# Transformer layer: convolution, dense feed-forward, biased attention, routed experts

A Trainium2 kernel in raw Bass, and a series of changes to it. Each change is traced through the code, then its result is given.

One NeuronCore program runs four hand-synchronised engine streams: the sync engine loads weights into a ring of four slabs, the scalar engine writes each slab's high part to `w_hi`, the vector engine writes the remainder to `w_lo`, and the tensor engine forms three products per block. `raw_in`, `hi_done`, `lo_done` and `slab_used` pass each slab around the ring. The last stage runs one job per expert, eight in all, plus `n_over` overflow jobs, each with seven gate/up chunks and fourteen down slabs. PSUM holds `acc` and `tb`, four 2 KiB banks each. In a chunk, `eg_mm`, `e_silu`, `eu_mm`, `e_act`, `et_tr`, `et_hi` and `et_lo` order the gate product, the Silu, the up product, the multiply and the transposes, and `sum_done` counts the jobs' additions into `x`.

## The inputs

The reference program's inputs, by name, type and shape:

~~~text
x: float32 [1, 256, 1024]
rel_bias: float32 [32, 48]
conv_norm: float32 [1, 1024]
conv_w_in: float32 [1, 1024, 2048]
conv_b_in: float32 [1, 2048]
conv_dw_w: float32 [1, 31, 1024]
conv_dw_b: float32 [1, 1024]
conv_ln_g: float32 [1, 1024]
conv_ln_b: float32 [1, 1024]
conv_w_out: float32 [1, 1024, 1024]
conv_b_out: float32 [1, 1024]
kv_norm: float32 [1024]
w_kv: float32 [1024, 6144]
k_norm: float32 [3, 64]
attn_norm: float32 [1, 1024]
w_q: float32 [1, 1024, 3072]
q_norm: float32 [1, 3, 64]
w_o: float32 [1, 1024, 1024]
ffn_norm: float32 [2, 1024]
ffn_w_gate: float32 [1, 1024, 2752]
ffn_w_up: float32 [1, 1024, 2752]
ffn_w_down: float32 [1, 2752, 1024]
moe_router: float32 [1, 1024, 8]
moe_w_gate: float32 [1, 8, 1024, 3584]
moe_w_up: float32 [1, 8, 1024, 3584]
moe_w_down: float32 [1, 8, 3584, 1024]
~~~

## The kernel

This version passes the check below. Parts that the changes do not touch are left out, as marked.

~~~python
from contextlib import ExitStack
import math
import numpy as np
import concourse.bass as bass
from concourse import mybir
P = 128
D = 1024
SEQ = 256
NB = SEQ // P
KC = D // P
CONV = 31
HEADS = 16
DH = 64
GROUPS = ((128, 1), (512, 4), (2048, 16))
NG = len(GROUPS)
QW = NG * HEADS * DH
BUCKETS = 32
MAX_DISTANCE = 2048
FF = 2752
FF_COLS = 344
FF_CHUNKS = FF // FF_COLS
FF_KC = -(-FF // P)
FF_TAIL = FF - (FF_KC - 1) * P
NE = 8
FE = 3584
FE_CHUNKS = FE // 512
FE_KC = FE // P
EPS = 1e-6
NEG = -1e30
RING = 4
SLAB = 2048
BW = 384
COPIES = 64
S_WIN = 0
S_WOUT = S_WIN + 8
S_FFN = S_WOUT + 4
S_DOWN = S_FFN + 4 * FF_CHUNKS
S_KVQ = S_DOWN + FF_KC // 2
S_WO = S_KVQ + 2 * 18
S_END = S_WO + 4
BASE = [(S_END - s + RING - 1) // RING for s in range(RING)]
PER_JOB = [11, 11, 10, 10]
MAX_JOBS = NE + 4
def host_constants():
    ident = np.eye(P, dtype=np.float32)
    before = np.triu(np.ones((P, P), np.float32), 1)
    iota = np.tile(np.arange(P, dtype=np.float32), (P, 1))
# ... lines 48 to 64 left out
def build(nc, a, out):
    f32, f32r, u32 = mybir.dt.float32, mybir.dt.float32r, mybir.dt.uint32
    i32 = mybir.dt.int32
    ALU, ACT, AX = mybir.AluOpType, mybir.ActivationFunctionType, mybir.AxisListType
    scratch_bias = nc.dram_tensor("bias_rows", (COPIES, HEADS, NG, BW), f32).ap()
    with ExitStack() as ctx:
        def sb(name, shape, dt=f32, where=ctx):
            return where.enter_context(nc.sbuf_tensor("sb_" + name, shape, dt))
        def sem(name):
            return ctx.enter_context(nc.semaphore(name))
# ... lines 75 to 86 left out
        def phase():
            return ExitStack()
# ... lines 89 to 156 left out
        acc = ctx.enter_context(nc.psum_tensor("acc", [P, 4, 512], f32))
        tb = ctx.enter_context(nc.psum_tensor("tb", [P, 4, 512], f32))
# ... lines 159 to 164 left out
        tables_in = sem("tables_in")
        cols_tr, cols_done, gains_done = sem("cols_tr"), sem("cols_done"), sem("gains_done")
        bias_mm, bias_rows, bias_out = sem("bias_mm"), sem("bias_rows"), sem("bias_out")
        sq_done, ms_done, sd_done, z_done = sem("sq_done"), sem("ms_done"), sem("sd_done"), sem("z_done")
# ... lines 169 to 185 left out
        gather_mm, xs_hi_done, xs_lo_done = sem("gather_mm"), sem("xs_hi_done"), sem("xs_lo_done")
        eg_mm, eu_mm, e_silu, e_act = sem("eg_mm"), sem("eu_mm"), sem("e_silu"), sem("e_act")
        et_tr, et_hi, et_lo = sem("et_tr"), sem("et_hi"), sem("et_lo")
        put_tr, put_t_done = sem("put_tr"), sem("put_t_done")
        y_mm, y_done, sc_mm, sum_done = sem("y_mm"), sem("y_done"), sem("sc_mm"), sem("sum_done")
        out_done = sem("out_done")
        C_DWB, C_CN, C_LG, C_LB, C_KVN, C_AN, C_F0 = range(CONV, CONV + 7)
        NCOL = CONV + 7
        def slab_view(t, s, k, n):
            return t[:, s, 0:k * n].rearrange("p (k n) -> p k n", k=k)
        def w_src(w, k0, k, c0, n):
            return w[k0 * P:(k0 + k) * P, c0:c0 + n].rearrange("(k p) n -> p k n", p=P)
# ... lines 198 to 221 left out
        def job_loops(eng, body, after_routing):
            with eng.Fori(0, NE) as j:
                body(j, j)
            eng.wait_ge(rt_done, 1)
            n_over = eng.value_load(n_over_ap, min_val=0, max_val=3)
            with eng.If(n_over > 0):
                with eng.Fori(0, n_over) as k:
                    body(k + NE, k)
        block = ctx.enter_context(nc.Block())
        def use_bytes(s, use):
            i = S_DOWN + FF_KC // 2 - 1
            if isinstance(use, int):
                extra = 16 if (s == i % RING and use >= i // RING) else 0
                return 16 * (use + 1) + extra
            return use * 16 + (16 + (16 if s == i % RING else 0))
        @block.sync
        def _(sp):
# ... lines 239 to 252 left out
            def load(i):
                s, use = i % RING, i // RING
                src, k, n = slabs[i]
                if use:
                    sp.wait_ge(lo_done[s], use)
                if src is None:
                    w = a["ffn_w_down"][0]
                    k0 = FF_KC - 2
                    sp.dma_start(raw[:, s, 0:D], w[k0 * P:(k0 + 1) * P, :]).then_inc(raw_in[s], 16)
                    sp.dma_start(raw[0:FF_TAIL, s, D:2 * D], w[(k0 + 1) * P:FF, :]).then_inc(raw_in[s], 16)
                else:
                    sp.dma_start(slab_view(raw, s, k, n), src).then_inc(raw_in[s], 16)
# ... lines 265 to 277 left out
            def load_bias(h):
                if h >= 2:
                    sp.wait_ge(at_max, 2 * (h - 1))
                for top_row in range(0, P, COPIES):
                    src = bass.AP(scratch_bias.tensor, h * NG * BW + P - 1 - top_row,
                                  [[HEADS * NG * BW - 1, COPIES], [BW, NG], [1, SEQ]])
                    sp.dma_start(bias_t[top_row:top_row + COPIES, h % 2, :, :], src).then_inc(bias_t_in[h % 2], 16)
# ... lines 285 to 297 left out
            def load_expert_slab(s, use, src, k, n):
                sp.wait_ge(lo_done[s], use)
                sp.dma_start(slab_view(raw, s, k, n), src).then_inc(raw_in[s], 16)
            for h in range(10, HEADS):
                load_bias(h)
            sp.wait_ge(res_done, 7)
            sp.dma_start(gain_row[:, :], a["ffn_norm"][1:2].to_broadcast([P, D])).then_inc(tables_in, 16)
            sp.dma_start(router[:, :, :], a["moe_router"][0].rearrange("(k p) e -> p k e", p=P)).then_inc(tables_in, 16)
            sp.dma_start(iota[:, :], a["c_iota"]).then_inc(tables_in, 16)
            sp.dma_start(before[:, :], a["c_before"]).then_inc(tables_in, 16)
            def job(j, expert):
                wg, wu, wd = (a[n][0, bass.ds(expert, 1)].rearrange("o k n -> (o k) n") for n in ("moe_w_gate", "moe_w_up", "moe_w_down"))
                with sp.Fori(0, FE_CHUNKS) as c:
                    for q, (w, kh) in enumerate(((wg, 0), (wg, 1), (wu, 0), (wu, 1))):
                        s = q
                        load_expert_slab(s, BASE[s] + j * PER_JOB[s] + c,
                                         w[kh * 512:(kh + 1) * 512, bass.ds(c * 512, 512)].rearrange("(k p) n -> p k n", p=P), 4, 512)
                for d in range(FE_KC // 2):
                    s = d % RING
                    load_expert_slab(s, j * PER_JOB[s] + (BASE[s] + FE_CHUNKS + d // RING), wd[2 * d * P:(2 * d + 2) * P, :].rearrange("(k p) n -> p k n", p=P), 2, D)
            with sp.Fori(0, NE) as j:
                job(j, j)
            sp.wait_ge(rt_done, 1)
            n_over = sp.value_load(over_i[0:1, 4:5], min_val=0, max_val=3)
            with sp.If(n_over > 0):
                with sp.Fori(0, n_over) as k:
                    expert = sp.value_load(over_i[0:1, bass.ds(k, 1)], min_val=0, max_val=NE - 1)
                    job(k + NE, expert)
            sp.wait_ge(sum_done, n_over + NE)
            sp.dma_start(out[0].rearrange("(b p) d -> p b d", p=P), x[:, :, :]).then_inc(out_done, 16)
            sp.wait_ge(out_done, 16)
        E_CONV_IN, E_CONV_OUT, E_FFN, E_KV, E_Q, E_KV2, E_Q2, E_O = range(8)
        nu = HEADS
        @block.tensor
        def _(pe):
            def transpose(o, i):
                n = i.shape[0]
                return nc.tensor.transpose(o, i, ident[0:n, 0:n])
            def three(o, hi_x, lo_x, hi_w, lo_w, start, stop):
                nc.tensor.matmul(o, hi_x, hi_w, start=start, stop=False)
                nc.tensor.matmul(o, hi_x, lo_w, start=False, stop=False)
                return nc.tensor.matmul(o, lo_x, hi_w, start=False, stop=stop)
            def slab_mm(i, k0, k, n, first, last, outs, xh=xt_hi, xl=xt_lo, rows=None):
                s, use = i % RING, i // RING
                pe.wait_ge(lo_done[s], use + 1)
                wh, wl = slab_view(w_hi, s, k, n), slab_view(w_lo, s, k, n)
                for kk in range(k):
                    r = slice(0, P if rows is None else rows[kk])
                    for tok, col, o in outs:
                        ins = three(o, xh[r, k0 + kk, tok], xl[r, k0 + kk, tok], wh[r, kk, col], wl[r, kk, col],
                                    first and kk == 0, last and kk == k - 1)
                ins.then_inc(slab_used[s], 1)
                return ins
            def blocks(bank, n):
                return [(slice(P * b, P * b + P), slice(0, n), acc[:, bank + b, 0:n]) for b in range(NB)]
            def to_xt(event, src):
                if event:
                    pe.wait_ge(xt_lo_done, 4 * event)
                pe.wait_ge(z_done, event + 1)
                for pair in range(4):
                    for kk in range(2):
                        for b in range(NB):
                            k = 2 * pair + kk
                            ins = transpose(tb[:, pair, kk * SEQ + b * P:kk * SEQ + b * P + P], src[:, b, k * P:k * P + P])
                    ins.then_inc(xt_tr, 1)
            pe.wait_ge(consts_in, 16)
            pe.wait_ge(rows_in, 16 * 12)
            for k in range(KC):
                transpose(acc[:, 0, k * 40:k * 40 + NCOL], vec_rows[0:NCOL, k * P:k * P + P])
            transpose(acc[:, 1, 0:2 * NG], kq_rows[0:2 * NG, :]).then_inc(cols_tr, 1)
            to_xt(E_CONV_IN, z)
            pe.wait_ge(xt_lo_done, 4)
            pe.wait_ge(cols_done, 1)
            pe.wait_ge(gains_done, 1)
            pe.wait_ge(bias_in, 32)
            pe.wait_ge(pad_done, 2)
            for c in range(2):
                if c:
                    pe.wait_ge(glu_u, c)
                for half in range(2):
                    for b in range(NB):
                        nc.tensor.matmul(acc[:, 2 * half + b, :], ones_row[0:1, :],
                                         bin_row[0:1, half * D + c * 512:half * D + c * 512 + 512], start=True, stop=False)
                    for kh in range(2):
                        ins = slab_mm(S_WIN + 4 * c + 2 * half + kh, 4 * kh, 4, 512, False, kh == 1, blocks(2 * half, 512))
                pe.wait_ge(slab_used[(S_WIN + 4 * c + 3) % RING], (S_WIN + 4 * c + 3) // RING + 1)
                pe.sem_inc(glu_mm, 1)
                pe.wait_ge(glu_u, c + 1)
                for pair in range(2):
                    for kk in range(2):
                        for b in range(NB):
                            k = 4 * c + 2 * pair + kk
                            ins = transpose(tb[:, 2 * c + pair, kk * SEQ + b * P:kk * SEQ + b * P + P], u_tok[:, b, k * P:k * P + P])
                    ins.then_inc(glu_tr, 1)
            pe.wait_ge(tables_in, 48)
            for g in range(NG):
                ins = nc.tensor.matmul(acc[0:HEADS, g, 0:BW], rel_sb[:, g * HEADS:(g + 1) * HEADS], hot_sb[:, g, :],
                                       start=True, stop=True)
            ins.then_inc(bias_mm, 1)
            pe.wait_ge(bias_rows, 1)
            pe.wait_ge(conv_done, CONV * KC)
# ... lines 399 to 403 left out
            to_xt(E_CONV_OUT, z)
            def residual_product(s0, event, n0, bias_row=None):
                pe.wait_ge(xt_lo_done, 4 * (event + 1))
                for c in range(2):
                    if bias_row is not None:
                        for b in range(NB):
                            nc.tensor.matmul(acc[:, 2 * c + b, :], ones_row[0:1, :], bias_row[0:1, c * 512:c * 512 + 512],
                                             start=True, stop=False)
                    for kh in range(2):
                        ins = slab_mm(s0 + 2 * c + kh, 4 * kh, 4, 512, bias_row is None and kh == 0, kh == 1, blocks(2 * c, 512))
                    i = s0 + 2 * c + 1
                    pe.wait_ge(slab_used[i % RING], i // RING + 1)
                    pe.sem_inc(res_mm, 1)
            residual_product(S_WOUT, E_CONV_OUT, 0, bout_row)
            pe.wait_ge(res_done, 2)
            to_xt(E_FFN, z_b)
            pe.wait_ge(xt_lo_done, 4 * (E_FFN + 1))
            for c in range(FF_CHUNKS):
# ... lines 422 to 426 left out
                pe.wait_ge(slab_used[(i + 1) % RING], (i + 1) // RING + 1)
                pe.sem_inc(ffg_mm, 1)
                if c:
                    pe.wait_ge(ff_act, c)
                for kh in range(2):
                    slab_mm(i + 2 + kh, 4 * kh, 4, FF_COLS, kh == 0, kh == 1, blocks(2, FF_COLS))
                pe.wait_ge(slab_used[(i + 3) % RING], (i + 3) // RING + 1)
                pe.sem_inc(ffu_mm, 1)
            pe.wait_ge(ff_act, FF_CHUNKS)
            def ff_transposes(d):
                if d >= 4:
                    pe.wait_ge(fft_lo, d - 3)
                for kk in range(2):
                    k = 2 * d + kk
                    n = min(P, FF - k * P)
                    for b in range(NB):
                        ins = transpose(tb[0:n, d % 4, kk * SEQ + b * P:kk * SEQ + b * P + P], act_ff[:, b, k * P:k * P + n])
                ins.then_inc(fft_tr, 1)
# ... lines 445 to 455 left out
            pe.wait_ge(slab_used[i % RING], i // RING + 1)
            pe.sem_inc(res_mm, 2)
            pe.wait_ge(res_done, 4)
            def head_transposes(half, m):
                n = 6 * half + (m if m < 3 else m - 3)
                pe.wait_ge(pr_kn, n + 1)
                if n >= 2:
                    pe.wait_ge(pr_t, n - 1)
                for kk in range(4):
                    for b in range(NB):
                        ins = transpose(tb[:, 2 * (n % 2) + kk // 2, (kk % 2) * SEQ + b * P:(kk % 2) * SEQ + b * P + P],
                                        kn[:, b, kk * P:kk * P + P])
                ins.then_inc(pr_tr, 1)
            def project(half):
                for m in range(9):
# ... lines 471 to 485 left out
                    pe.wait_ge(slab_used[(i + 1) % RING], (i + 1) // RING + 1)
                    pe.sem_inc(pr_mm, 1)
                    if 1 <= m <= 3 or m >= 7:
                        head_transposes(half, m - 1)
                head_transposes(half, 8)
            def qk(n):
                h, b = (n // 2) % 8, n % 2
                if n >= 2:
                    pe.wait_ge(at_max, n - 1)
                half = slice(DH * (h % 2), DH * (h % 2) + DH)
                nk = P * (b + 1)
                for g in range(NG):
                    t = g * 4 + h // 2
                    o = acc[:, 2 * (n % 2) + g // 2, (g % 2) * SEQ:(g % 2) * SEQ + nk]
                    ins = nc.tensor.matmul(o, q_t[half, t, b * P:b * P + P], k_t[half, t, 0:nk], start=True, stop=True)
                ins.then_inc(at_qk, 1)
            def probs_transposes(n):
                h, b = (n // 2) % 8, n % 2
                pe.wait_ge(at_exp, n + 1)
                if n:
                    pe.wait_ge(at_ta, n)
                    pe.wait_ge(at_tv, n)
                nk = P * (b + 1)
                for q in range(NG * (b + 1)):
                    ins = transpose(tb[:, q // 4, (q % 4) * P:(q % 4) * P + P], probs[n % 2][:, q * P:q * P + P])
                ins.then_inc(at_tr, 1)
# ... lines 512 to 550 left out
                for k in range(KC):
                    ins = nc.tensor.matmul(acc[:, b, 0:NE], h_t[:, k, b * P:b * P + P], router[:, k, :],
                                           start=k == 0, stop=k == KC - 1)
            ins.then_inc(rt_mm, 1)
            pe.wait_ge(rt_rank_in, 1)
            nc.tensor.matmul(acc[:, 2, 0:NE], before[:, :], chosen[:, 0, :], start=True, stop=True)
            nc.tensor.matmul(acc[:, 2, 8:8 + NE], ones[:, :], chosen[:, 0, :], start=True, stop=False, skip_group_check=True)
            nc.tensor.matmul(acc[:, 2, 8:8 + NE], before[:, :], chosen[:, 1, :], start=False, stop=True, skip_group_check=True)
            nc.tensor.matmul(acc[:, 3, 0:NE], ones[:, :], chosen[:, 0, :], start=True, stop=False)
            nc.tensor.matmul(acc[:, 3, 0:NE], ones[:, :], chosen[:, 1, :], start=False, stop=True).then_inc(rt_rank, 1)
            def gather(job):
                pe.wait_ge(pick_done, job + 1)
                for k in range(KC):
                    for b in range(NB):
                        ins = nc.tensor.matmul(tb[:, k // 4, (k % 4) * P:(k % 4) * P + P], h_tok[:, b, k * P:k * P + P],
                                               pick[:, b, :], start=b == 0, stop=b == NB - 1)
                ins.then_inc(gather_mm, 1)
            gather(0)
            def expert_slab(s, use, xh, xl, k0, k, n, first, last, outs):
                pe.wait_ge(lo_done[s], use + 1)
                wh, wl = slab_view(w_hi, s, k, n), slab_view(w_lo, s, k, n)
                for kk in range(k):
                    for col, o in outs:
                        ins = three(o, xh[:, k0 + kk, :], xl[:, k0 + kk, :], wh[:, kk, col], wl[:, kk, col],
                                    first and kk == 0, last and kk == k - 1)
                return ins
            def act_transposes(jc):
                pe.wait_ge(e_act, jc)
                pe.wait_ge(et_lo, jc - 1)
                for q in range(4):
                    ins = transpose(tb[:, 2, q * P:q * P + P], act_e[:, q * P:q * P + P])
                ins.then_inc(et_tr, 1)
            def job(j):
                col = slice(0, 512)
                pe.wait_ge(xs_lo_done, j + 1)
                pe.wait_ge(sum_done, j)
                def chunk(c, first):
                    jc = j * FE_CHUNKS + c
                    if first:
                        pass
                    pe.wait_ge(e_silu, jc)
                    for q in range(2):
                        ins = expert_slab(q, BASE[q] + j * PER_JOB[q] + c, xs_hi, xs_lo, 4 * q, 4, 512, q == 0, q == 1, [(col, acc[:, 0, :])])
                        ins.then_inc(slab_used[q], 1)
                    pe.wait_ge(slab_used[1], BASE[1] + j * PER_JOB[1] + c + 1)
                    pe.sem_inc(eg_mm, 1)
                    if not first:
                        act_transposes(jc)
                    pe.wait_ge(e_act, jc)
                    for q in range(2):
                        s = 2 + q
                        ins = expert_slab(s, BASE[s] + j * PER_JOB[s] + c, xs_hi, xs_lo, 4 * q, 4, 512, q == 0, q == 1, [(col, acc[:, 1, :])])
                        ins.then_inc(slab_used[s], 1)
                    pe.wait_ge(slab_used[3], BASE[3] + j * PER_JOB[3] + c + 1)
                    pe.sem_inc(eu_mm, 1)
                chunk(0, True)
                with pe.Fori(1, FE_CHUNKS) as c:
                    chunk(c, False)
                outs = [(slice(512 * c, 512 * c + 512), acc[:, 2 + c, :]) for c in range(2)]
                n_down = FE_KC // 2
                for d in range(n_down):
                    s = d % RING
                    if d == 2:
                        act_transposes((j + 1) * FE_CHUNKS)
                        gather(j + 1)
                        pe.wait_ge(put_done, j + 1)
                        for b in range(NB):
                            ins = transpose(tb[:, 3, b * P:b * P + P], put[:, b, :])
                        ins.then_inc(put_tr, 1)
                    if d == n_down - 2:
                        pe.wait_ge(et_lo, (j + 1) * FE_CHUNKS)
                    ins = expert_slab(s, j * PER_JOB[s] + (BASE[s] + FE_CHUNKS + d // RING), aet_hi, aet_lo, 2 * d, 2, D, d == 0, d == n_down - 1, outs)
                    ins.then_inc(slab_used[s], 1)
                s = (n_down - 1) % RING
                pe.wait_ge(slab_used[s], BASE[s] + (j + 1) * PER_JOB[s])
                pe.sem_inc(y_mm, 1)
                pe.wait_ge(y_done, j + 1)
                pe.wait_ge(put_t_done, j + 1)
                pe.wait_ge(xs_lo_done, j + 2)
                for b in range(NB):
                    for c in range(2):
                        ins = nc.tensor.matmul(tb[:, 2 * b + c, :], put_t[:, b, :], y_e[:, c * 512:c * 512 + 512], start=True, stop=True)
                ins.then_inc(sc_mm, 1)
            job_loops(pe, lambda j, k: job(j), None)
        @block.scalar
        def _(act):
            state = {"split": 0, "step": 0}
            def step(ins):
                ins.then_inc(act_step, 1)
                state["step"] += 1
            def settle():
                act.wait_ge(act_step, state["step"])
            def split_slot(s, use):
                act.wait_ge(raw_in[s], use_bytes(s, use))
                if not (isinstance(use, int) and use == 0):
                    act.wait_ge(slab_used[s], use)
                nc.scalar.copy(w_hi[:, s, :], raw[:, s, :]).then_inc(hi_done[s], 1)
            def split_to(n):
                while state["split"] < min(n, S_END):
                    i = state["split"]
                    split_slot(i % RING, i // RING)
                    state["split"] += 1
            def to_xt(event, fn, per_bank=1):
                for pair in range(4):
                    act.wait_ge(xt_tr, 4 * event + pair + 1)
                    for kk in range(2):
                        k = 2 * pair + kk
                        ins = fn(k, tb[:, pair, kk * SEQ:(kk + 1) * SEQ])
                    ins.then_inc(xt_hi_done, 1)
            def gain_fn(col):
                return lambda k, t: nc.scalar.activation(xt_hi[:, k, :], t, ACT.Copy, scale=cols[:, k, col:col + 1])
            def norm_stats(n, scr):
                for b in range(NB):
                    ins = nc.scalar.activation(scr[:, b, :], x[:, b, :], ACT.Square, accum_out=ss[:, b:b + 1])
                ins.then_inc(sq_done, 1)
                act.wait_ge(ms_done, n + 1)
                nc.scalar.activation(sd, ms, ACT.Sqrt).then_inc(sd_done, 1)
            act.wait_ge(x_in, 16)
            norm_stats(0, z)
            split_to(2)
            act.wait_ge(cols_tr, 1)
            nc.scalar.copy(cols[:, :, 0:NCOL], acc[:, 0, 0:KC * 40].rearrange("p (k c) -> p k c", k=KC)[:, :, 0:NCOL]).then_inc(cols_done, 1)
            act.wait_ge(cols_done, 1)
            act.wait_ge(gains_done, 1)
            to_xt(E_CONV_IN, gain_fn(C_CN))
            split_to(4)
            for c in range(2):
                act.wait_ge(glu_mm, c + 1)
                nc.scalar.activation(sig[:, :, :], acc[:, 2:4, :], ACT.Sigmoid).then_inc(glu_sig, 1)
                split_to(8 + 4 * c - 4)
                for pair in range(2):
                    act.wait_ge(glu_tr, 2 * c + pair + 1)
                    k = 4 * c + 2 * pair
                    nc.scalar.copy(u_t[:, k:k + 2, CONV - 1:], tb[:, 2 * c + pair, :].rearrange("p (k t) -> p k t", k=2)).then_inc(glu_t, 1)
                split_to(8 + 4 * c)
            act.wait_ge(var_done, 1)
            nc.scalar.activation(sd, ms, ACT.Sqrt).then_inc(lnsd_done, 1)
            for pair in range(4):
                act.wait_ge(xt_tr, 4 * E_CONV_OUT + pair + 1)
                for kk in range(2):
                    k = 2 * pair + kk
                    step(nc.scalar.activation(act_tmp[:, k, :], tb[:, pair, kk * SEQ:(kk + 1) * SEQ], ACT.Silu,
                                              scale=cols[:, k, C_LG:C_LG + 1], bias=cols[:, k, C_LB:C_LB + 1]))
                settle()
                nc.scalar.copy(xt_hi[:, 2 * pair:2 * pair + 2, :], act_tmp[:, 2 * pair:2 * pair + 2, :]).then_inc(xt_hi_done, 1)
# ... lines 696 to 723 left out
            def heads_out(half, m):
                n = 6 * half + (m if m < 3 else m - 3)
                g = m % 3
                dst, gain = (k_t, qk_gain[:, g:g + 1]) if m < 3 else (q_t, qk_gain[:, NG + g:NG + g + 1])
                act.wait_ge(pr_tr, n + 1)
                for i in range(2):
                    k0 = 4 * g + 2 * i
                    ins = nc.scalar.activation(dst[:, k0:k0 + 2, :], tb[:, 2 * (n % 2) + i, :].rearrange("p (k t) -> p k t", k=2),
                                               ACT.Copy, scale=gain)
                ins.then_inc(pr_t, 1)
# ... lines 734 to 758 left out
                for n in range(nu * half, nu * half + nu):
                    b = n % 2
                    nk = P * (b + 1)
                    act.wait_ge(at_max, n + 1)
                    if n >= 2:
                        act.wait_ge(at_tr, n - 1)
                    nc.scalar.activation(probs[n % 2][:, 0:NG * nk], scores[:, n % 2, 0:NG * nk], ACT.Exp,
                                         bias=small[:, 20 + n % 2:21 + n % 2], accum_out=small[:, 24 + n % 4:25 + n % 4]).then_inc(at_exp, 1)
                    act.wait_ge(at_tr, n + 1)
                    if n >= 2:
                        act.wait_ge(at_pv, n - 1)
                    w = 3 * P if b == 0 else 4 * P
                    nc.scalar.copy(probs_t[:, n % 2, 0:w], tb[:, 0, 0:w]).then_inc(at_ta, 1)
            to_xt(E_O, lambda k, t: nc.scalar.copy(xt_hi[:, k, :], t))
            act.wait_ge(res_done, 7)
            norm_stats(3, h_tok)
            act.wait_ge(xt_tr, 4 * (E_O + 1) + 1)
            for i in range(4):
                ins = nc.scalar.copy(h_t[:, 2 * i:2 * i + 2, :], tb[:, i, :].rearrange("p (k t) -> p k t", k=2))
            ins.then_inc(ht_done, 1)
            act.wait_ge(rt_v, 1)
            nc.scalar.activation(gate2[:, :, 1], gate2[:, :, 0], ACT.Exp).then_inc(rt_e, 1)
            def gather_out(job):
                act.wait_ge(gather_mm, job + 1)
                nc.scalar.copy(xs_hi[:, :, :], tb[:, 0:2, :].rearrange("p i (k t) -> p (i k) t", t=P)).then_inc(xs_hi_done, 1)
            gather_out(0)
            def act_out(jc, kc):
                act.wait_ge(et_tr, jc)
                nc.scalar.copy(aet_hi[:, kc, :], tb[:, 2, :].rearrange("p (k t) -> p k t", k=4)).then_inc(et_hi, 1)
            def job(j):
                def chunk(c, first):
                    jc = j * FE_CHUNKS + c
                    for s in range(RING):
                        split_slot(s, BASE[s] + j * PER_JOB[s] + c)
                    act.wait_ge(eg_mm, jc + 1)
                    act.wait_ge(e_act, jc)
                    nc.scalar.activation(silu_e[:, :], acc[:, 0, :], ACT.Silu).then_inc(e_silu, 1)
                    if not first:
                        act_out(jc, bass.ds(c * 4 - 4, 4))
                chunk(0, True)
                with act.Fori(1, FE_CHUNKS) as c:
                    chunk(c, False)
                for it in range(4):
                    for s in range(RING if it < 3 else 2):
                        split_slot(s, j * PER_JOB[s] + (BASE[s] + FE_CHUNKS + it))
                    if it == 0:
                        act_out((j + 1) * FE_CHUNKS, slice(24, 28))
                        gather_out(j + 1)
                        act.wait_ge(put_tr, j + 1)
                        nc.scalar.copy(put_t[:, :, :], tb[:, 3, 0:SEQ].rearrange("p (b t) -> p b t", b=NB)).then_inc(put_t_done, 1)
            job_loops(act, lambda j, k: job(j), None)
        @block.vector
        def _(dve):
            V = nc.vector
            state = {"split": 0, "step": 0}
            def step(ins):
                ins.then_inc(dve_step, 1)
                state["step"] += 1
            def settle():
                dve.wait_ge(dve_step, state["step"])
            def split_slot(s, use):
                dve.wait_ge(hi_done[s], use + 1)
                V.tensor_tensor(w_lo[:, s, :], raw[:, s, :], w_hi[:, s, :].bitcast(f32), ALU.subtract).then_inc(lo_done[s], 1)
            def split_to(n):
                while state["split"] < min(n, S_END):
                    i = state["split"]
                    split_slot(i % RING, i // RING)
                    state["split"] += 1
            def norm(n, dst):
                dve.wait_ge(sq_done, n + 1)
                V.tensor_scalar(ms, ss, 1.0 / D, EPS, ALU.mult, ALU.add).then_inc(ms_done, 1)
                dve.wait_ge(sd_done, n + 1)
                step(V.reciprocal(rr, sd))
                settle()
                for b in range(NB):
                    ins = V.tensor_scalar(dst[:, b, :], x[:, b, :], rr[:, b:b + 1], None, ALU.mult)
                return ins
            def to_xt(event, fn):
                for pair in range(4):
                    dve.wait_ge(xt_hi_done, 4 * event + pair + 1)
                    for kk in range(2):
                        k = 2 * pair + kk
                        ins = fn(k, tb[:, pair, kk * SEQ:(kk + 1) * SEQ])
                    ins.then_inc(xt_lo_done, 1)
            def gain_fn(col):
                return lambda k, t: V.scalar_tensor_tensor(xt_lo[:, k, :], t, cols[:, k, col:col + 1],
                                                           xt_hi[:, k, :].bitcast(f32), ALU.mult, ALU.subtract)
            V.memset(ones_row[0:1, :], 1.0).then_inc(pad_done, 1)
            V.memset(u_t[:, :, 0:CONV - 1], 0.0).then_inc(pad_done, 1)
            norm(0, z).then_inc(z_done, 1)
            split_to(2)
            dve.wait_ge(cols_tr, 1)
            V.tensor_scalar(qk_gain[:, 0:NG], acc[:, 1, 0:NG], 1.0, None, ALU.mult)
            V.tensor_scalar(qk_gain[:, NG:2 * NG], acc[:, 1, NG:2 * NG], DH ** -0.5, None, ALU.mult).then_inc(gains_done, 1)
            dve.wait_ge(cols_done, 1)
            to_xt(E_CONV_IN, gain_fn(C_CN))
            split_to(4)
            def conv(k):
                for t in range(CONV):
                    if t == 0:
                        ins = V.tensor_scalar(conv_t[:, k, :], u_t[:, k, 0:SEQ], cols[:, k, 0:1], cols[:, k, C_DWB:C_DWB + 1], ALU.mult, ALU.add)
                    else:
                        dve.wait_ge(conv_done, CONV * k + t)
                        ins = V.scalar_tensor_tensor(conv_t[:, k, :], u_t[:, k, t:t + SEQ], cols[:, k, t:t + 1], conv_t[:, k, :], ALU.mult, ALU.add)
                    ins.then_inc(conv_done, 1)
            for c in range(2):
                dve.wait_ge(glu_sig, c + 1)
                V.tensor_tensor(u_tok[:, :, c * 512:c * 512 + 512], acc[:, 0:2, :], sig[:, :, :], ALU.mult).then_inc(glu_u, 1)
                split_to(4 + 4 * c)
                split_to(8 + 4 * c)
            dve.wait_ge(bias_mm, 1)
            V.tensor_tensor(bias_sb[:, :, :], acc[0:HEADS, 0:NG, 0:BW], mask_sb[:, :, :], ALU.add).then_inc(bias_rows, 1)
            for k in range(KC):
                dve.wait_ge(glu_t, k // 2 + 1)
                conv(k)
# ... lines 874 to 891 left out
            def residual(n0):
                for c in range(2):
                    dve.wait_ge(res_mm, n0 + c + 1)
                    V.tensor_tensor(x[:, :, c * 512:c * 512 + 512], x[:, :, c * 512:c * 512 + 512], acc[:, 2 * c:2 * c + 2, :], ALU.add).then_inc(res_done, 1)
# ... lines 896 to 964 left out
            def rest(n):
                b = n % 2
                dve.wait_ge(at_tr, n + 1)
                if n >= 2:
                    dve.wait_ge(at_pv, n - 1)
                if b:
                    V.tensor_copy(probs_t[:, n % 2, 4 * P:6 * P], tb[:, 1, 0:2 * P]).then_inc(at_tv, 1)
                else:
                    V.engine_nop().then_inc(at_tv, 1)
            def normalise(n):
                h, b = n // 2, n % 2
                r = small[:, 28 + n % 4:29 + n % 4]
                step(V.reciprocal(r, small[:, 24 + n % 4:25 + n % 4]))
                dve.wait_ge(at_pv, n + 1)
                settle()
                V.tensor_scalar(o_tok[:, b, h * DH:(h + 1) * DH], tb[:, 2 + n % 2, 0:DH], r, None, ALU.mult).then_inc(at_o, 1)
# ... lines 981 to 1058 left out
                for b in range(NB):
                    settle()
                    step(V.tensor_tensor(over[:, 6, :], over[:, 2 + k, :], share[:, b, 0:NE], ALU.mult))
                    step(V.tensor_scalar(over[:, 7, :], rank[:, b, 0:NE], float(-P), None, ALU.add))
                    settle()
                    step(V.tensor_tensor(over[:, 7, :], over[:, 2 + k, :], over[:, 7, :], ALU.mult))
                    settle()
                    step(V.reduce_sum(share[:, b, NE + k:NE + k + 1], over[:, 6, :], AX.X))
                    step(V.reduce_sum(rank[:, b, NE + k:NE + k + 1], over[:, 7, :], AX.X))
            settle()
            step(V.tensor_copy(over_i[:, 0:3], small[:, 40:43]))
            V.tensor_copy(over_i[:, 4:5], over[:, 1, NE - 1:NE]).then_inc(rt_done, 1)
            dve.wait_ge(rt_done, 1)
            settle()
            def pick_of(job, value):
                V.tensor_copy(rk_now[:, :].unsqueeze(2), rank[:, :, bass.ds(job, 1)]).then_inc(rk_sem, 1)
                dve.wait_ge(rk_sem, value + 1)
                for b in range(NB):
                    ins = V.tensor_scalar(pick[:, b, :], iota[:, :], rk_now[:, b:b + 1], None, ALU.is_equal)
                ins.then_inc(pick_done, 1)
            def gather_out(job):
                dve.wait_ge(xs_hi_done, job + 1)
                V.tensor_tensor(xs_lo[:, :, :], tb[:, 0:2, :].rearrange("p i (k t) -> p (i k) t", t=P), xs_hi[:, :, :].bitcast(f32), ALU.subtract).then_inc(xs_lo_done, 1)
            pick_of(0, 0)
            gather_out(0)
            def e_mult(jc):
                dve.wait_ge(eu_mm, jc)
                dve.wait_ge(e_silu, jc)
                dve.wait_ge(et_tr, jc - 1)
                V.tensor_tensor(act_e[:, :], acc[:, 1, :], silu_e[:, :], ALU.mult).then_inc(e_act, 1)
            def act_out(jc, kc):
                dve.wait_ge(et_hi, jc)
                V.tensor_tensor(aet_lo[:, kc, :], tb[:, 2, :].rearrange("p (k t) -> p k t", k=4), aet_hi[:, kc, :].bitcast(f32), ALU.subtract).then_inc(et_lo, 1)
            def job(j):
                V.tensor_copy(sh_now[:, :].unsqueeze(2), share[:, :, bass.ds(j, 1)]).then_inc(sh_sem, 1)
                dve.wait_ge(sh_sem, j + 1)
                dve.wait_ge(pick_done, j + 1)
                for b in range(NB):
                    ins = V.tensor_scalar(put[:, b, :], pick[:, b, :], sh_now[:, b:b + 1], None, ALU.mult)
                ins.then_inc(put_done, 1)
                dve.wait_ge(put_done, j + 1)
                pick_of(j + 1, j + 1)
                def chunk(c, first):
                    jc = j * FE_CHUNKS + c
                    for s in range(2):
                        split_slot(s, BASE[s] + j * PER_JOB[s] + c)
                    if not first:
                        e_mult(jc)
                    for s in range(2, 4):
                        split_slot(s, BASE[s] + j * PER_JOB[s] + c)
                    if not first:
                        act_out(jc, bass.ds(c * 4 - 4, 4))
                chunk(0, True)
                with dve.Fori(1, FE_CHUNKS) as c:
                    chunk(c, False)
                for it in range(4):
                    for s in range(RING if it < 3 else 2):
                        split_slot(s, j * PER_JOB[s] + (BASE[s] + FE_CHUNKS + it))
                        if it == 0 and s == 1:
                            e_mult((j + 1) * FE_CHUNKS)
                    if it == 0:
                        act_out((j + 1) * FE_CHUNKS, slice(24, 28))
                        gather_out(j + 1)
                dve.wait_ge(y_mm, j + 1)
                V.tensor_copy(y_e[:, :], acc[:, 2:4, :].rearrange("p i n -> p (i n)")).then_inc(y_done, 1)
                dve.wait_ge(sc_mm, j + 1)
                V.tensor_tensor(x[:, :, :].rearrange("p b d -> p (b d)"), x[:, :, :].rearrange("p b d -> p (b d)"),
                                tb[:, :, :].rearrange("p i n -> p (i n)"), ALU.add).then_inc(sum_done, 1)
            job_loops(dve, lambda j, k: job(j), None)
        return
def kernel(**inputs):
# ... lines 1130 to 1135 left out
    for name, v in arrays.items():
        feed["in_" + name] = v
        args[name] = nc.dram_tensor("in_" + name, v.shape, mybir.dt.from_np(v.dtype), kind="ExternalInput").ap()
    out = nc.dram_tensor("out_0", (1, SEQ, D), mybir.dt.float32, kind="ExternalOutput").ap()
# ... lines 1140 to 1143 left out
~~~

## The check

Each version is built for the chip and then run in the instruction-level simulator with its race detector on. The run must end, and the outputs must be finite and agree with the reference within bounds. A version can fail by a data race (a PSUM bank conflict among them), a semaphore race, a deadlock, NaN or inf, wrong values, a read of memory that it has not written, or a refusal by the build. The simulator fills memory that was never written with NaN and refuses most reads of bytes that still belong to an earlier tile.

## Change 1, to the kernel above

~~~diff
--- before.py
+++ after.py
@@ -323,7 +323,7 @@
                 with sp.Fori(0, n_over) as k:
                     expert = sp.value_load(over_i[0:1, bass.ds(k, 1)], min_val=0, max_val=NE - 1)
                     job(k + NE, expert)
-            sp.wait_ge(sum_done, n_over + NE)
+            sp.wait_ge(sum_done, n_over + (NE + 1))
             sp.dma_start(out[0].rearrange("(b p) d -> p b d", p=P), x[:, :, :]).then_inc(out_done, 16)
             sp.wait_ge(out_done, 16)
         E_CONV_IN, E_CONV_OUT, E_FFN, E_KV, E_Q, E_KV2, E_Q2, E_O = range(8)
@@ -360,6 +360,7 @@
                             k = 2 * pair + kk
                             ins = transpose(tb[:, pair, kk * SEQ + b * P:kk * SEQ + b * P + P], src[:, b, k * P:k * P + P])
                     ins.then_inc(xt_tr, 1)
+            pe.sem_inc(et_tr, 1)
             pe.wait_ge(consts_in, 16)
             pe.wait_ge(rows_in, 16 * 12)
             for k in range(KC):
@@ -575,20 +576,18 @@
                                     first and kk == 0, last and kk == k - 1)
                 return ins
             def act_transposes(jc):
-                pe.wait_ge(e_act, jc)
-                pe.wait_ge(et_lo, jc - 1)
+                pe.wait_ge(e_act, jc + 1)
+                pe.wait_ge(et_lo, jc)
                 for q in range(4):
                     ins = transpose(tb[:, 2, q * P:q * P + P], act_e[:, q * P:q * P + P])
                 ins.then_inc(et_tr, 1)
             def job(j):
                 col = slice(0, 512)
                 pe.wait_ge(xs_lo_done, j + 1)
-                pe.wait_ge(sum_done, j)
+                pe.wait_ge(sum_done, j + 1)
                 def chunk(c, first):
                     jc = j * FE_CHUNKS + c
-                    if first:
-                        pass
-                    pe.wait_ge(e_silu, jc)
+                    pe.wait_ge(e_silu, jc + 1)
                     for q in range(2):
                         ins = expert_slab(q, BASE[q] + j * PER_JOB[q] + c, xs_hi, xs_lo, 4 * q, 4, 512, q == 0, q == 1, [(col, acc[:, 0, :])])
                         ins.then_inc(slab_used[q], 1)
@@ -596,7 +595,7 @@
                     pe.sem_inc(eg_mm, 1)
                     if not first:
                         act_transposes(jc)
-                    pe.wait_ge(e_act, jc)
+                    pe.wait_ge(e_act, jc + 1)
                     for q in range(2):
                         s = 2 + q
                         ins = expert_slab(s, BASE[s] + j * PER_JOB[s] + c, xs_hi, xs_lo, 4 * q, 4, 512, q == 0, q == 1, [(col, acc[:, 1, :])])
@@ -618,7 +617,7 @@
                             ins = transpose(tb[:, 3, b * P:b * P + P], put[:, b, :])
                         ins.then_inc(put_tr, 1)
                     if d == n_down - 2:
-                        pe.wait_ge(et_lo, (j + 1) * FE_CHUNKS)
+                        pe.wait_ge(et_lo, (j + 1) * FE_CHUNKS + 1)
                     ins = expert_slab(s, j * PER_JOB[s] + (BASE[s] + FE_CHUNKS + d // RING), aet_hi, aet_lo, 2 * d, 2, D, d == 0, d == n_down - 1, outs)
                     ins.then_inc(slab_used[s], 1)
                 s = (n_down - 1) % RING
@@ -665,6 +664,7 @@
                 ins.then_inc(sq_done, 1)
                 act.wait_ge(ms_done, n + 1)
                 nc.scalar.activation(sd, ms, ACT.Sqrt).then_inc(sd_done, 1)
+            act.sem_inc(e_silu, 1)
             act.wait_ge(x_in, 16)
             norm_stats(0, z)
             split_to(2)
@@ -783,7 +783,7 @@
                 nc.scalar.copy(xs_hi[:, :, :], tb[:, 0:2, :].rearrange("p i (k t) -> p (i k) t", t=P)).then_inc(xs_hi_done, 1)
             gather_out(0)
             def act_out(jc, kc):
-                act.wait_ge(et_tr, jc)
+                act.wait_ge(et_tr, jc + 1)
                 nc.scalar.copy(aet_hi[:, kc, :], tb[:, 2, :].rearrange("p (k t) -> p k t", k=4)).then_inc(et_hi, 1)
             def job(j):
                 def chunk(c, first):
@@ -791,7 +791,7 @@
                     for s in range(RING):
                         split_slot(s, BASE[s] + j * PER_JOB[s] + c)
                     act.wait_ge(eg_mm, jc + 1)
-                    act.wait_ge(e_act, jc)
+                    act.wait_ge(e_act, jc + 1)
                     nc.scalar.activation(silu_e[:, :], acc[:, 0, :], ACT.Silu).then_inc(e_silu, 1)
                     if not first:
                         act_out(jc, bass.ds(c * 4 - 4, 4))
@@ -843,6 +843,8 @@
             def gain_fn(col):
                 return lambda k, t: V.scalar_tensor_tensor(xt_lo[:, k, :], t, cols[:, k, col:col + 1],
                                                            xt_hi[:, k, :].bitcast(f32), ALU.mult, ALU.subtract)
+            for s0 in (e_act, et_lo, sum_done):
+                dve.sem_inc(s0, 1)
             V.memset(ones_row[0:1, :], 1.0).then_inc(pad_done, 1)
             V.memset(u_t[:, :, 0:CONV - 1], 0.0).then_inc(pad_done, 1)
             norm(0, z).then_inc(z_done, 1)
@@ -1083,8 +1085,8 @@
             gather_out(0)
             def e_mult(jc):
                 dve.wait_ge(eu_mm, jc)
-                dve.wait_ge(e_silu, jc)
-                dve.wait_ge(et_tr, jc - 1)
+                dve.wait_ge(e_silu, jc + 1)
+                dve.wait_ge(et_tr, jc)
                 V.tensor_tensor(act_e[:, :], acc[:, 1, :], silu_e[:, :], ALU.mult).then_inc(e_act, 1)
             def act_out(jc, kc):
                 dve.wait_ge(et_hi, jc)
~~~

The change adds one increment each to `et_tr`, `e_silu`, `e_act`, `et_lo` and `sum_done` near the start of their engines' streams, and raises waits on them by one. Two things are to be checked: whether every wait on these five semaphores carries the added one, and whether each added increment comes from the engine that makes that semaphore's later increments.

`et_tr` has two printed waits, in the scalar `act_out` and in `e_mult`. `e_silu` has two, at the gate product and in `e_mult`. `e_act` has three, in `act_transposes`, at the up product and in the scalar `chunk`. `et_lo` has two, in `act_transposes` and before the last down slabs. `sum_done` has two, at the store and at the start of a job. The diff raises all eleven by one, so each threshold names the same real event.

The smallest thresholds are met. Job 0, chunk 0 needs `sum_done`, `e_silu` and `e_act` at 1; `e_mult(1)` needs `et_tr` at 1; `act_transposes(1)` needs `et_lo` at 1. The store awaits 1 + 8 + `n_over`.

`pe.sem_inc(et_tr, 1)` is on the engine of the transposes, `act.sem_inc(e_silu, 1)` on that of the Silu, and the vector loop covers `e_act`, `et_lo` and `sum_done`, all raised later by `V.tensor_tensor`. Each added increment precedes the real ones in its stream and stands for no work, so a count of n + 1 means n finished events.

Verdict: it passes the check.

Result: the version passed the check.

## Change 2, to the kernel above

~~~diff
--- before.py
+++ after.py
@@ -368,7 +368,6 @@
             to_xt(E_CONV_IN, z)
             pe.wait_ge(xt_lo_done, 4)
             pe.wait_ge(cols_done, 1)
-            pe.wait_ge(gains_done, 1)
             pe.wait_ge(bias_in, 32)
             pe.wait_ge(pad_done, 2)
             for c in range(2):
~~~

The change removes the tensor engine's wait on `gains_done` before the first input products. Two things are to be checked: whether both vector reads of `acc[:, 1, ...]` into `qk_gain` finish before the tensor engine next writes that bank, and whether every scalar read of `qk_gain` in `heads_out` still follows `gains_done`.

The two `V.tensor_scalar` reads of `acc[:, 1, 0:NG]` and `acc[:, 1, NG:2 * NG]` follow each other on the strict FIFO vector queue, and the second carries `.then_inc(gains_done, 1)`. The scalar engine runs `act.wait_ge(gains_done, 1)` before `to_xt(E_CONV_IN, gain_fn(C_CN))`, whose four pairs raise `xt_hi_done` to 4. The vector `to_xt` waits for those four and raises `xt_lo_done` to 4. The tensor engine keeps `pe.wait_ge(xt_lo_done, 4)`.

Between `cols_tr` and that wait the tensor engine writes only `tb`. Its next write into the bank is the `ones_row` matmul with `half` 0 and `b` 1, into `acc[:, 1, :]`, behind the wait. `xt_lo_done` at 4 requires `xt_hi_done` at 4, which requires `gains_done` at 1, so both reads are finished.

`heads_out` takes `qk_gain[:, g:g + 1]` or `qk_gain[:, NG + g:NG + g + 1]` as `scale=gain` on the scalar engine. The scalar wait on `gains_done` is untouched and stands earlier in that same stream, ahead of the first `to_xt`, so every such read follows both writes.

Verdict: it passes the check.

Result: the version passed the check.

## Change 3, on top of change 1

~~~diff
--- before.py
+++ after.py
@@ -595,7 +595,7 @@
                     pe.sem_inc(eg_mm, 1)
                     if not first:
                         act_transposes(jc)
-                    pe.wait_ge(e_act, jc + 1)
+                    pe.wait_ge(e_act, jc)
                     for q in range(2):
                         s = 2 + q
                         ins = expert_slab(s, BASE[s] + j * PER_JOB[s] + c, xs_hi, xs_lo, 4 * q, 4, 512, q == 0, q == 1, [(col, acc[:, 1, :])])
@@ -617,7 +617,7 @@
                             ins = transpose(tb[:, 3, b * P:b * P + P], put[:, b, :])
                         ins.then_inc(put_tr, 1)
                     if d == n_down - 2:
-                        pe.wait_ge(et_lo, (j + 1) * FE_CHUNKS + 1)
+                        pe.wait_ge(et_lo, (j + 1) * FE_CHUNKS)
                     ins = expert_slab(s, j * PER_JOB[s] + (BASE[s] + FE_CHUNKS + d // RING), aet_hi, aet_lo, 2 * d, 2, D, d == 0, d == n_down - 1, outs)
                     ins.then_inc(slab_used[s], 1)
                 s = (n_down - 1) % RING
~~~

The change lowers by one the tensor engine's wait on `e_act` before the up product and its wait on `et_lo` before the last down slabs. Two things are to be checked: whether `e_mult` has read `acc[:, 1, :]` before the next up product overwrites it, and whether the last chunk's `aet_lo` columns are written before the down product reads them.

`e_act` starts at 1, so `pe.wait_ge(e_act, jc)` now covers only `jc - 1` multiplies, while the up product of chunk `jc` needs `e_mult(jc)` to have read `acc[:, 1, :]`. In chunks 1 to 6 the tensor engine first calls `act_transposes(jc)`, which waits for `e_act` at `jc + 1`. In chunk 0 of a later job, the previous job's `act_transposes((j + 1) * FE_CHUNKS)` at `d == 2` waited for that same count. Job 0, chunk 0 has no earlier multiply. The read is finished each time.

`aet_lo` columns 24 to 27 come from the vector `act_out((j + 1) * FE_CHUNKS, slice(24, 28))`, issued at `it == 0`. They are read at `d` 12 and 13. At `d` 12 `expert_slab` waits on `lo_done[0]` for the slab split at `it` 3. Before that split the vector engine issues `gather_out` and eight other splits, all after `act_out`. The Trainium skill, "TensorE: Matmul & The Clock Gate", makes the vector queue strict FIFO, so that `lo_done[0]` count already orders the columns before the product.

Verdict: it passes the check.

Result: the version passed the check.

## Change 4, to the kernel above

~~~diff
--- before.py
+++ after.py
@@ -360,6 +360,7 @@
                             k = 2 * pair + kk
                             ins = transpose(tb[:, pair, kk * SEQ + b * P:kk * SEQ + b * P + P], src[:, b, k * P:k * P + P])
                     ins.then_inc(xt_tr, 1)
+            pe.sem_inc(et_tr, 1)
             pe.wait_ge(consts_in, 16)
             pe.wait_ge(rows_in, 16 * 12)
             for k in range(KC):
~~~

The change adds one increment of `et_tr` near the start of the tensor engine's stream and leaves every wait on `et_tr` unchanged. Two things are to be checked: whether the scalar `act_out` reads `tb[:, 2, :]` only after its own chunk's transposes, and whether `e_mult` overwrites `act_e` only after the transposes of the previous chunk have read it.

In chunk `c` of 1 or more, the tensor engine raises `eg_mm` to `jc + 1` and only then calls `act_transposes(jc)`, which writes four blocks of `tb[:, 2, ...]`. The scalar engine waits for `eg_mm` at `jc + 1` and `e_act` at `jc`, runs the Silu, and enters `act_out(jc, ...)`, whose guard is `act.wait_ge(et_tr, jc)`.

With the added increment, `et_tr` is already `jc` after `jc - 1` transpose groups. In job 0, chunk 1, `jc` is 1 and the start-up increment alone meets the wait. `e_act` at 1 releases the tensor engine's transposes and the scalar engine's Silu alike, and nothing then orders the copy to `aet_hi` behind the transposes, so it can read `tb[:, 2, :]`, one whole 2 KiB bank, while the transposes write it. The Trainium skill, "PSUM — Partial Sum Buffer", calls this a collision that the hardware does not arbitrate.

`e_mult(jc)` also waits for `eu_mm` at `jc`. That up product follows the transposes `jc - 1` in the tensor engine's stream, and matmuls complete in program order, so `act_e` is safe. The unordered read of `tb` decides.

Verdict: it fails with a data race.

Result: the version failed with a data race.

~~~text
PsumBankConflict: PSUM bank conflict (core 0): Activation READ(tb) and the earlier PE WRITE(tb) both use PSUM bank 6, partitions 0-31, and nothing orders them: the earlier instruction is PE instruction #3117 and engine Activation is only synchronized with PE instructions through #3113. Two engines may not access one 2048-byte PSUM bank within the same 32-partition quadrant at the same time, reads included and whether or not their bytes overlap (here partitions 0-127 on PE and 0-127 on Activation): the bank is one single-ported RAM per partition and the hardware does not arbitrate. On trn2 the NEFF runs to completion and NRT reports TRAINIUM_NC_ERROR_TYPE_PSUM_COLLISION (NRT_EXEC_COMPLETED_WITH_ERR, code 1004), a colliding read can return corrupted data and a colliding Activation or DVE write is mostly dropped; measured for every pairing of a PE write, an Activation read or write and a DVE read or write in one block, clean across quadrants and across banks. Order the two with a semaphore wait, or put them on different banks. (neuron-cc's scheduler fences such pairs, in a pass concourse does not run; Tile serializes the accesses to each PSUM bank.)
[cut]
~~~

## Change 5, on top of change 1

~~~diff
--- before.py
+++ after.py
@@ -323,7 +323,7 @@
                 with sp.Fori(0, n_over) as k:
                     expert = sp.value_load(over_i[0:1, bass.ds(k, 1)], min_val=0, max_val=NE - 1)
                     job(k + NE, expert)
-            sp.wait_ge(sum_done, n_over + (NE + 1))
+            sp.wait_ge(sum_done, n_over + NE)
             sp.dma_start(out[0].rearrange("(b p) d -> p b d", p=P), x[:, :, :]).then_inc(out_done, 16)
             sp.wait_ge(out_done, 16)
         E_CONV_IN, E_CONV_OUT, E_FFN, E_KV, E_Q, E_KV2, E_Q2, E_O = range(8)
~~~

The change lowers by one the count of `sum_done` that the sync engine awaits before it stores `x` to `out`. Two things are to be checked: whether the vector engine's last addition into `x` is complete before the store reads it, and whether the awaited count matches the initial increment plus one for each job, with `n_over` zero or positive.

In the version it starts from, the vector engine raises `sum_done` once at start-up and once per job, on the `V.tensor_tensor` that adds `tb` into `x`. The sync engine's store of `x` stands behind `sp.wait_ge(sum_done, n_over + NE)`. Its earlier waits in a job are on `lo_done`, for slabs split before `y_mm` and therefore before that job's addition. The store can thus begin when `sum_done` reaches `n_over + NE`, with one addition still to come. That addition waits for `sc_mm`, and its wait does not involve `out_done`. It can write `x` while the DMA into `out` is reading it.

With `n_over` 0 there are 8 jobs and `sum_done` ends at 9; the awaited 8 is reached after 7 additions. With `n_over` 3 there are 11 jobs and `sum_done` ends at 12; the awaited 11 is reached after 10. The count is one short in either case, because it leaves out the start-up increment. The store and the last job's write to `x` are unordered, and `out` can miss that job's contribution.

Verdict: it fails with a data race.

Result: the version failed with a data race.

~~~text
RaceCondition: Single-core race (core 0)
WRITE(sb_x) without proper synchronization with prior op READ(sb_x) that updates out_done to 16, but this WRITE only waited on out_done >= 0. The prior op is SDMA packets on HWDGE queue of SP (qSPDynamicHW) engines 0,1,2,3,4,5,6,7,8,9,10,11,12,13,14,15 (#488 on engine 0).
Prior Instruction I-655 :  SP DMACopy wait:S[sum_done]>=R[SP_tmp_651] out=[dt.float32@out_0_set:[[1024, 128], [131072, 2], [1, 1024]]] in=[dt.float32@sb_x_set:[[2048, 128], [1024, 2], [1, 1024]]] queue=qSPDynamicHW mode=Copy oob_is_err=True cce_op=AluOpType.bypass single_packet=False ant_dge_precooked=True  update:S[out_done]+=16
[cut]
~~~

## Change 6, on top of change 1

~~~diff
--- before.py
+++ after.py
@@ -584,10 +584,12 @@
             def job(j):
                 col = slice(0, 512)
                 pe.wait_ge(xs_lo_done, j + 1)
-                pe.wait_ge(sum_done, j + 1)
+                pe.wait_ge(sum_done, j)
                 def chunk(c, first):
                     jc = j * FE_CHUNKS + c
-                    pe.wait_ge(e_silu, jc + 1)
+                    if first:
+                        pass
+                    pe.wait_ge(e_silu, jc)
                     for q in range(2):
                         ins = expert_slab(q, BASE[q] + j * PER_JOB[q] + c, xs_hi, xs_lo, 4 * q, 4, 512, q == 0, q == 1, [(col, acc[:, 0, :])])
                         ins.then_inc(slab_used[q], 1)
~~~

The change lowers by one the tensor engine's waits on `sum_done` at the start of a job and on `e_silu` before the gate product. Two things are to be checked: whether the vector addition into `x` has read `tb` before the next job writes it, and whether the scalar engine has read `acc[:, 0, :]` before the next gate product overwrites it.

`sum_done` starts at 1, so `pe.wait_ge(sum_done, j)` covers only `j - 1` additions, and job `j` needs the addition of job `j - 1` to have read `tb`. Before its first gate product, `expert_slab` waits for `lo_done[0]` at `BASE[0] + j * PER_JOB[0] + 1`. The vector engine makes that split inside job `j`, after the previous job's addition into `x`. The Trainium skill, "PSUM — Partial Sum Buffer", calls the scalar and vector queues strict FIFO. The first write to `tb` in the job, `act_transposes` in chunk 1, comes later still, so the addition has finished reading.

`e_silu` also starts at 1, so `pe.wait_ge(e_silu, jc)` covers only `jc - 1` Silus, and gate product `jc` needs the Silu of chunk `jc - 1`. The same `lo_done[0]` wait names this chunk's slab. The vector split behind it waits on `hi_done[0]`, raised by a scalar copy that follows the preceding chunk's Silu on the scalar queue, also across a job boundary. The Silu has therefore read `acc[:, 0, :]` before the product overwrites it.

Verdict: it passes the check.

Result: the version passed the check.
